# A change to a kernel

A Trainium2 kernel in raw Bass. Each change is traced through the code before it is run; then its result is given, and at the end why.

## The inputs

From the reference program:

~~~python
D_MODEL = 1024
BATCH = 1
SEQ = 256
DEPTH = 2
REL_BUCKETS = 32
REL_MAX_EXACT = 16
REL_MAX_DIST = 128
ATTN_HEADS = 8
GLA_HEADS = 4
GLA_DK = 64
GLA_DV = 128
GLA_RANK = 16
GLA_TAU = 16.0
GLA_CHUNK = 64
SWA_HEADS = ATTN_HEADS
SWA_KV_HEADS = 2
SWA_DH = 64
SWA_WINDOW = 128
MOBA_HEADS = ATTN_HEADS
MOBA_KV_HEADS = 2
MOBA_DH = 128
MOBA_BLOCK = 256
MOBA_TOPK = 3
MOBA_Q_CHUNK = 32
EPS = 1e-6
A_WIDTH = GLA_HEADS * GLA_DV
B_WIDTH = SWA_HEADS * SWA_DH
C_WIDTH = MOBA_HEADS * MOBA_DH
EVEN_WIDTH = A_WIDTH + B_WIDTH
EVEN_SPLITS = (GLA_HEADS * GLA_DK, GLA_HEADS * GLA_DK, A_WIDTH, GLA_RANK, A_WIDTH,
               B_WIDTH, SWA_KV_HEADS * SWA_DH, SWA_KV_HEADS * SWA_DH, B_WIDTH)
EVEN_COLS = 2832
ODD_SPLITS = (C_WIDTH, MOBA_KV_HEADS * MOBA_DH, MOBA_KV_HEADS * MOBA_DH, C_WIDTH)
ODD_COLS = 2560
N_EVEN = (DEPTH + 1) // 2
N_ODD = DEPTH // 2
PLE_DIM = 256
N_EVEN_2 = (DEPTH + 1) // 2
N_ODD_2 = DEPTH // 2
DA_HEADS = 4
DA_HEAD_DIM = 64
ROPE_THETA = 500000.0
def setup_inputs(seed=0):
    out = dict(first_inputs(seed))
    for name, value in second_inputs(seed + 1).items():
        if name != "x":
            out[name + "_2"] = value
    for name, value in third_inputs(seed + 2).items():
        if name != "x":
            out[name + "_3"] = value
    return out
def setup_inputs(seed=0):
    import zlib
    import numpy as np
    out = dict(_drawn_inputs(seed))
    spreads = {}
    factors = {'c_ln_b_2': 2.748,
     'attn_norm_g_3': 2.7,
     'mla_q_norm_g_3': 8.0,
     'mla_kv_norm_g_3': 8.0,
     'ffn_norm_g_3': 4.087,
     'final_norm_g_3': 2.979}
    for name, (base, spread) in spreads.items():
        noise = np.random.default_rng([zlib.crc32(name.encode()), seed]).standard_normal(out[name].shape)
        drawn = base * np.exp(spread * noise) if base else spread * noise
        out[name] = jnp.asarray(drawn.astype(out[name].dtype))
    for name, factor in factors.items():
        out[name] = (out[name] * factor).astype(out[name].dtype)
    return out
~~~

## The kernel

This version passes the check below. Parts that the changes do not touch are left out, as marked.

~~~python
import concourse.bass as bass
from concourse import mybir
F32 = mybir.dt.float32
F32R = mybir.dt.float32r
I32 = mybir.dt.int32
U32 = mybir.dt.uint32
ALU = mybir.AluOpType
ACT = mybir.ActivationFunctionType
AX_X = mybir.AxisListType.X
ENG = mybir.EngineType
ds = bass.ds
P = 128
D = 1024
KT = D // P
SEQ = 256
NT = SEQ // P
META = 16
# ... lines 18 to 24 left out
FG = FF // (2 * P)
# ... lines 26 to 39 left out
WORK = 9216
# ... lines 41 to 43 left out
SCR = WORK - D
# ... lines 45 to 60 left out
class Prog:
# ... lines 62 to 64 left out
        self.chunk = self.again = 0
# ... lines 66 to 68 left out
        other.chunk, other.again = self.chunk, AHEAD + MOE_CHUNKS
        return other
    def tell(self, ins, sem):
        ins.then_inc(sem, 1)
        self.sent[sem.num] = self.sent.get(sem.num, 0) + 1
    def told(self, sem):
        return sem, self.sent[sem.num]
    def next(self, sem, by=1):
        self.passed[sem.num] = self.passed.get(sem.num, 0) + by
        return sem, self.passed[sem.num]
    def step(self, ins):
        self.tell(ins, self.own)
    def join(self):
        self.e.wait_ge(*self.told(self.own))
def last_layer(X):
    return 1 + NEXP + (NEXP if X.again else 0)
class Flow:
    def __init__(self, nc, name):
# ... lines 87 to 89 left out
        self.high_made, self.split, self.used = sem("high_made"), sem("split"), sem("used")
        self.silu, self.acted, self.act_turned = sem("silu"), sem("acted"), sem("act_turned")
        self.act_high, self.act_low = sem("act_high"), sem("act_low")
# ... lines 93 to 108 left out
class Kernel:
# ... lines 110 to 114 left out
        self.high = buf("high", [P, RING, CHUNK], F32R)
        self.low = buf("low", [P, RING, CHUNK], F32R)
        self.consts = buf("consts", [P, N_CONST])
        self.cols = buf("cols", [P, N_COLS])
        self.rows = buf("rows", [P, N_ROWS])
        self.wide = buf("wide", [P, 2, D])
# ... lines 121 to 127 left out
        self.mixT = tuple(nc.alloc_sbuf_tensor_at(f"mixT_{name}", [P, 4, SEQ], F32R, offset=mix_at + 16 * SEQ * n)
                          for n, name in enumerate(("high", "low")))
        work_at = nc.sbuf_base
        self.work = buf("work", [P, WORK])
# ... lines 132 to 135 left out
        self.small = buf("small", [P, 256])
        self.both_gains = self.small[:, 224:240]
        self.ps = nc.alloc_psum_tensor("ps", [P, 8, 512], F32)
# ... lines 139 to 144 left out
        self.main = Flow(nc, "chunk")
# ... lines 146 to 151 left out
    def col(self, name, k):
# ... lines 153 to 173 left out
def stream_part(k, flow, first, last, offset):
    sp, stream = k.nc.sync, k.a["stream"]
    def load(n, turn):
        for half in range(2):
            if type(turn) is not int or n >= RING:
                sp.wait_ge(flow.split, turn * (2 * RING) + (2 * (n - RING) + half + 1))
            cols = slice(half * HALF, (half + 1) * HALF)
            sp.dma_start(k.ring[:, n % RING, cols], stream[turn * RING + (n + offset), half, :, :]).then_inc(
# ... lines 182 to 194 left out
def split_high(A, k, flow, c, i=0, halves=(0, 1)):
    slot = c % RING
    for half in halves:
        cols = slice(half * HALF, (half + 1) * HALF)
# ... lines 199 to 201 left out
        A.e.copy(k.high[:, slot, cols], k.ring[:, slot, cols]).then_inc(flow.high_made, 1)
def split_low(V, k, flow, c, i=0, halves=(0, 1)):
    slot = c % RING
    for half in halves:
        cols = slice(half * HALF, (half + 1) * HALF)
        V.e.wait_ge(flow.high_made, i * (2 * RING) + (2 * c + half + 1))
        V.e.tensor_tensor(k.low[:, slot, cols], k.ring[:, slot, cols], k.high[:, slot, cols].bitcast(F32),
                          ALU.subtract).then_inc(flow.split, 1)
def wait_split(T, flow, c, i=0):
    T.e.wait_ge(flow.split, i * (2 * RING) + (2 * c + 2))
def weights(k, c, lo, n):
    slot = c % RING
    return k.high[:, slot, lo:lo + n], k.low[:, slot, lo:lo + n]
def times(T, out, x, w, start, stop, **more):
    T.e.matmul(out, x[0], w[0], start=start, stop=False, **more)
    T.e.matmul(out, x[0], w[1], start=False, stop=False, **more)
    return T.e.matmul(out, x[1], w[0], start=False, stop=stop, **more)
def high_times(T, out, x, w, start, **more):
    T.e.matmul(out, x[0], w[0], start=start, stop=False, **more)
    T.e.matmul(out, x[0], w[1], start=False, stop=False, **more)
def low_times(T, out, x, w, stop, **more):
    return T.e.matmul(out, x[1], w[0], start=False, stop=stop, **more)
def wait_high(T, k, short=0):
    T.e.wait_ge(k.s["parts_high"], T.passed[k.s["parts_low"].num] - short)
def wait_low(T, k, short=0):
    T.e.wait_ge(k.s["parts_low"], T.passed[k.s["parts_low"].num] - short)
def split_high_next(A, k, c, halves=(0, 1)):
    if c < k.n_chunks + A.again:
        split_high(A, k, k.main, c, 0, halves)
def split_low_next(V, k, c, halves=(0, 1)):
# ... lines 232 to 234 left out
    step = 2 if sum(tiles) <= 256 else 1
    return [range(k0, min(k0 + step, k_tiles)) for k0 in range(0, k_tiles, step)]
def turn_pe(T, k, src, tiles, k_tiles, freed="parts_low", at=0):
    width = sum(tiles)
    banks = turn_banks(tiles, k_tiles)
    for b, ks in enumerate(banks):
        if b >= 4:
            T.e.wait_ge(*T.next(k.s[freed]))
        for n, kt in enumerate(ks):
            col = n * width
# ... lines 245 to 255 left out
def turn_act(A, k, tiles, k_tiles, high, gain=None, at=0, k0=0):
    width = sum(tiles)
    for b, ks in enumerate(turn_banks(tiles, k_tiles)):
        A.e.wait_ge(*A.next(k.s["turned"]))
        for n, kt in enumerate(ks):
            g = gain_of(k, gain, k0 + kt)
            ins = A.e.activation(high[:, kt, 0:width], k.ps[:, at + b % 4, n * width:(n + 1) * width], ACT.Copy,
                                 scale=g)
        A.tell(ins, k.s["parts_high"])
def turn_dve(V, k, tiles, k_tiles, dst, gain=None, at=0, k0=0):
    width = sum(tiles)
    high, low = dst
# ... lines 268 to 276 left out
def preload(A, k, func):
    A.e.activation(k.small[0:1, 218:219], k.small[0:1, 216:217], func)
def newton(V, k, out, var, scratch, done=None):
    V.e.wait_ge(*V.next(k.s["root"]))
# ... lines 281 to 287 left out
def scale_of(k):
    return k.small[:, 46:48]
def first_scale_of(k):
    return k.small[:, 50:52]
def var_of(k):
    return k.small[:, 44:46]
def squares_of(k, n):
    return k.small[:, 36 + 4 * n:40 + 4 * n]
def gained_of(k):
    return k.area(0, NT, D)
# ... lines 298 to 305 left out
def turn_pair(T, k, b, turned="turned"):
    turn_columns(T, k, b, 0)
    T.tell(turn_columns(T, k, b, 1), k.s[turned])
def turn_first(T, k, turned="turned"):
    turn_pair(T, k, 0, turned)
    turn_pair(T, k, 1, turned)
def turn_last(T, k, t, turned="turned"):
# ... lines 313 to 317 left out
    turn_dve(V, k, TWO, 4, k.xT, gain, at=4)
def turn_last_dve(V, k, gain):
    turn_dve(V, k, TWO, 4, tuple(part[:, 4:8, :] for part in k.xT), gain, at=6, k0=4)
def first_products(T, k, sem, bank):
    c = T.chunk
    high, low = k.xT
    parts = k.s["parts_low"]
# ... lines 325 to 354 left out
    for b in range(2):
        T.next(parts)
# ... lines 357 to 363 left out
def first_chunk_pe(T, k):
    T.tell(first_products(T, k, k.s["added"], 0), k.main.used)
    T.chunk += 1
def first_pairs_pe(T, k, tiles):
    c = T.chunk
    high, low = k.xT
    wait_split(T, k.main, c)
    T.e.wait_ge(k.s["evac"], T.next(k.s["evac"], N_OUT)[1] - 1)
    def terms(t, kt):
        x = (high[:, kt, t * P:(t + 1) * P], low[:, kt, t * P:(t + 1) * P])
        return T, k.ps[:, 0, t * CW:(t + 1) * CW], x, weights(k, c, kt * CW, CW)
    for b in range(4):
        T.next(k.s["parts_low"])
        wait_high(T, k)
        for t in range(NT):
# ... lines 379 to 381 left out
            for kt in (2 * b, 2 * b + 1):
                high_times(*terms(t, kt), t == 0 and kt == 0, skip_group_check=True)
        wait_low(T, k)
        for t in range(NT):
            for kt in (2 * b, 2 * b + 1):
                ins = low_times(*terms(t, kt), kt == KT - 1, skip_group_check=True)
# ... lines 388 to 391 left out
    T.chunk += 1
def square_act(A, k, half):
    cols = slice(half * 512, (half + 1) * 512)
    for t in range(NT):
# ... lines 396 to 401 stand in the diff
def roots_act(A, k, twice):
    if twice:
        A.e.wait_ge(*A.next(k.s["gained"]))
        for t in range(NT):
            ins = A.e.activation(k.mix[:, t, :], gained_of(k)[:, t, :], ACT.Square,
                                 accum_out=squares_of(k, 1)[:, t:t + 1])
        A.tell(ins, k.s["squared"])
        root_act(A, k, first_scale_of(k))
    root_act(A, k, scale_of(k))
def deferred_act(A, k, gain, sem, first, last, twice=False, start=False):
    turn_act(A, k, TWO, 4, k.xT[0], gain, at=4)
# ... lines 413 to 415 left out
    A.step(square_act(A, k, 0))
    preload(A, k, ACT.Sqrt)
# ... lines 418 to 420 left out
    else:
        A.e.wait_ge(*A.next(sem, last))
    A.join()
    A.tell(square_act(A, k, 1), k.s["squared"])
# ... lines 425 to 429 left out
def scaled(A, k):
    A.e.wait_ge(*A.next(k.s["scaled"]))
def mean_dve(V, k):
    ss, var = squares_of(k, 0), var_of(k)
    V.e.wait_ge(*V.next(k.s["squared"]))
    V.step(V.e.tensor_tensor(var, ss[:, 0:2], ss[:, 2:4], ALU.add))
    V.join()
    V.tell(V.e.tensor_scalar(var, var, 1.0 / D, 1e-6, ALU.mult, ALU.add), k.s["var_made"])
    return var, k.small[:, 48:50]
def scale_h_dve(V, k):
    var, tmp = mean_dve(V, k)
    newton(V, k, scale_of(k), var, tmp, k.s["scaled"])
    return scale_of(k)
def scale_twice_dve(V, k, ahead=None):
    gained, r1, r = gained_of(k), first_scale_of(k), scale_of(k)
    V.e.wait_ge(*V.next(k.s["final_loaded"], 16))
    for t in range(NT):
        ins = V.e.tensor_tensor(gained[:, t, :], k.h[:, t, :], k.wide[:, 0, :], ALU.mult)
    V.tell(ins, k.s["gained"])
    var, tmp = mean_dve(V, k)
# ... lines 450 to 453 left out
    V.e.wait_ge(*V.next(k.s["squared"]))
# ... lines 455 to 458 left out
    V.tell(V.e.tensor_scalar(var, var, 1.0 / D, 1e-6, ALU.mult, ALU.add), k.s["var_made"])
    newton(V, k, r, var, tmp)
    V.join()
    V.tell(V.e.tensor_tensor(r, r, r1, ALU.mult), k.s["scaled"])
    V.e.wait_ge(*V.told(k.s["gained"]))
    for t in range(NT):
        V.step(V.e.tensor_scalar(k.h[:, t, :], gained[:, t, :], r1[:, t:t + 1], None, ALU.mult))
def load_row_act(A, k, name):
    at = WIDE_ROWS.index(name)
    A.e.dma_start(k.wide[:, 0, :], k.a["wide_rows"][:, at * D:(at + 1) * D].to_broadcast([P, D])).then_inc(
# ... lines 469 to 471 left out
def meta_square_act(A, k):
    A.e.wait_ge(k.s["spatial_loaded"], 64)
    A.tell(A.e.activation(k.work[0:META, 6144 + D:6144 + 2 * D], meta_of(k), ACT.Square,
                          accum_out=k.small[0:META, 52:53]), k.s["squared"])
def meta_var_dve(V, k):
    V.e.wait_ge(*V.next(k.s["squared"]))
    V.tell(V.e.tensor_scalar(k.small[0:META, 53:54], k.small[0:META, 52:53], 1.0 / D, 1e-6, ALU.mult, ALU.add),
           k.s["var_made"])
def meta_root_act(A, k):
    A.e.wait_ge(*A.next(k.s["var_made"]))
# ... lines 482 to 487 left out
def meta_products_pe(T, k, c, kts):
    for kt in kts:
        w = weights(k, c, kt * CW, CW)
        T.e.matmul(k.ps[0:3 * META, 2, 0:CW], k.metaT[:, kt, :], w[0], start=(kt == 0), stop=False,
                   skip_group_check=True)
        ins = T.e.matmul(k.ps[0:META, 2, 0:CW], k.metaT[:, kt, 0:META], w[1], start=False, stop=(kt == KT - 1),
                         skip_group_check=True)
    return ins
def meta_sum_dve(V, k, n, mat, width=CW):
# ... lines 497 to 505 left out
def meta_parts_dve(V, k):
    scaled_rows = k.work[:, 6144 + D:6144 + D + KT * META].rearrange("p (k m) -> p k m", k=KT)
    high, low = k.metaT[:, :, 0:META], k.metaT[:, :, 2 * META:3 * META]
# ... lines 509 to 516 left out
def units_signalled(u):
    return 2 * FG + FG * (u - 1) if u else 0
# ... lines 519 to 521 left out
        self.n, self.i, self.e, self.first, self.last = n, i, n // FG, n % FG == 0, n % FG == FG - 1
        self.up = (c0 + 3 * n - 1 if n else c0, c0 + 3 * n if n else c0 + 1)
        self.down = c0 + 3 * n + 1
        self.units = units_signalled(u0) + n
        self.hidden = k.ps[:, 4 + par, :].rearrange("p (m w) -> p m w", m=2)
        self.bank, self.turned = k.ps[:, 4 + par, :], k.ps[:, 6 + par, 0:2 * P]
        self.act = k.area(SWI, 2, 2 * P)[:, par, :]
        self.silu = k.area(SWI + 512, 2, 2 * P)[:, par, :]
        self.parts = tuple(part[:, 2 * P * par:2 * P * (par + 1)] for part in k.smallT)
# ... lines 531 to 540 left out
def hidden_of(k):
    return (k.area(SWI + 512, 2, SEQ), k.ps[:, 4:6, :].rearrange("p f (m w) -> p f m w", m=2),
            tuple(part[:, 0:512].rearrange("p (f s) -> p f s", f=2) for part in k.smallT))
def scale_rows(k):
    return k.area(SWI, SEQ), k.area(SWI + 256, NT, P)
def dense_pe(T, k, u):
    high, low = k.xT
    flow, c0 = k.main, T.chunk
    acts = hidden_of(k)[2]
    sem, parts = k.s["added"], k.s["parts_low"]
    def products(f, c, m, kts):
        for kt in kts:
            ins = times(T, k.ps[:, 4 + f, m * SEQ:(m + 1) * SEQ], weights(k, c, kt * CW + m * P, P),
                        (high[:, kt, 0:SEQ], low[:, kt, 0:SEQ]), m == 0 and kt == 0, kt == KT - 1,
                        skip_group_check=True)
# ... lines 556 to 566 left out
    def first():
# ... lines 568 to 580 left out
        for b in range(2):
            T.next(parts)
# ... lines 583 to 594 left out
    def sums(f, t, half, c, start=False, stop=False):
        return times(T, k.ps[:, 2 * t + half, :], tuple(part[:, f, t * P:(t + 1) * P] for part in acts),
                     weights(k, c, f * D + half * 512, 512), start, stop, skip_group_check=True)
    def down(f, c, i, start):
        T.e.wait_ge(flow.act_low, i * 2 + (units_signalled(u) + f + 1))
# ... lines 600 to 603 left out
    def turn_round(i, start=False):
        T.e.wait_ge(flow.acted, i * 2 + (units_signalled(u) + 1))
# ... lines 606 to 609 left out
        T.e.wait_ge(flow.acted, i * 2 + (units_signalled(u) + 2))
# ... lines 611 to 622 left out
        turn_round(i)
    i, c = FG - 2, c0 + 3 * FG - 1
    T.e.wait_ge(flow.acted, i * 2 + (units_signalled(u) + 1))
    up(0, c - 3)
# ... lines 627 to 632 stand in the diff
    T.e.wait_ge(flow.act_low, (FG - 1) * 2 + (units_signalled(u) + 1))
    for t in range(NT):
        sums(0, t, 0, c)
    T.e.wait_ge(flow.act_low, (FG - 1) * 2 + (units_signalled(u) + 2))
    for t in range(NT):
        T.tell(sums(1, t, 0, c, stop=True), k.s["ffn_made"])
    sums(0, 0, 1, c)
# ... lines 640 to 651 stand in the diff
def skip_split_low(V, k, flow, c, i=0):
    if type(i) is not int or c < k.n_chunks + V.again:
        split_low(V, k, flow, c, i)
def dense_act(A, k, u):
    flow, c0 = k.main, A.chunk
    places, sums, (high, low) = hidden_of(k)
    def silu(f, i):
        A.e.wait_ge(flow.act_turned, i * 2 + (units_signalled(u) + f + 1))
# ... lines 660 to 670 stand in the diff
    skip_split(A, k, flow, c0 + 1 + AHEAD)
    with k.nc.Fori(0, FG - 1, engines=(ENG.Activation,)) as i:
        parts(0, i)
        silu(1, i)
        skip_split(A, k, flow, c0 + 2 + AHEAD, i)
        parts(1, i)
# ... lines 677 to 680 left out
    parts(0, FG - 1, True)
    parts(1, FG - 1, True)
    skip_split(A, k, flow, c0 + 3 * FG - 1 + AHEAD)
    A.chunk += FFN_CHUNKS
def dense_dve(V, k, u):
    flow, c0 = k.main, V.chunk
    places, sums, (high, low) = hidden_of(k)
    spread, diagonal = scale_rows(k)
    def scale(f, i, c):
        V.e.wait_ge(flow.used, i * RING + c + 1)
        V.e.tensor_tensor(places[:, f, :], sums[:, f, 0, :], spread, ALU.mult).then_inc(flow.act_turned, 1)
# ... lines 692 to 700 stand in the diff
        ins = V.e.tensor_scalar(diagonal[:, t, :], k.const("ident"), scale_of(k)[:, t:t + 1], None, ALU.mult)
    V.tell(ins, k.s["diagonal"])
    skip_split_low(V, k, flow, c0 + AHEAD)
    V.e.wait_ge(*V.next(k.s["scale_spread"]))
    V.step(V.e.tensor_copy(spread, k.ps[:, 6, 0:SEQ]))
    V.join()
    scale(0, 0, c0)
    gate(0, 0)
    skip_split_low(V, k, flow, c0 + 1 + AHEAD)
    with k.nc.Fori(0, FG - 1, engines=(ENG.DVE,)) as i:
        scale(1, i, c0 + 1)
        parts(0, i)
        skip_split_low(V, k, flow, c0 + 2 + AHEAD, i)
        gate(1, i)
        parts(1, i)
        scale(0, i + 1, c0 - 1)
        skip_split_low(V, k, flow, c0 + 3 + AHEAD, i)
        gate(0, i + 1)
# ... lines 719 to 726 stand in the diff
    if t and half:
        V.e.wait_ge(k.main.used, V.chunk)
    else:
        V.e.wait_ge(*V.next(k.s["ffn_made"]))
    cols = slice(half * 512, (half + 1) * 512)
    V.tell(V.e.scalar_tensor_tensor(k.h[:, t, cols], k.ps[:, 2 * t + half, :], scale_of(k)[:, t:t + 1],
                                    k.h[:, t, cols], ALU.mult, ALU.add), k.s["ffn_added"])
# ... lines 734 to 743 left out
def stats(k):
    return tuple(k.small[:, at:at + 32].rearrange("p (h t) -> p h t", t=NT) for at in (64, 96, 128))
def attended(T, k):
    T.e.wait_ge(k.s["outed"], T.passed[k.s["outed"].num])
def wait_product(X, k, n, n_all, made):
    if n < n_all - 1:
        X.e.wait_ge(*X.next(made))
# ... lines 751 to 794 left out
    def __init__(self, heads, keys, q, kk, values, blocks, scale, bias, out, dv, score, prob, outs, meta=None,
                 sink=None, gate=None, paired=False, turned=None, inverse=None):
# ... lines 797 to 799 left out
        self.scale, self.bias, self.out, self.dv, self.sink, self.gate = scale, bias, out, dv, sink, gate
# ... lines 801 to 829 left out
        bank, at = self.outs[h % 2]
# ... lines 831 to 843 left out
    bank, at = a.prob[h % 2]
    n = 0
    for t in range(NT):
        for col in a.whole(t):
# ... lines 848 to 854 left out
def step_pe(T, k, a, s):
    scores_pe(T, k, a, s)
    h = s - 2
    if h >= 0:
# ... lines 859 to 862 left out
        for t in range(NT):
            out = a.got(k, h)[:, t * a.dv:(t + 1) * a.dv]
            last = len(a.blocks) - NT + t
# ... lines 866 to 882 left out
    for b, lo, hi in ((0, 0, SEQ), (1, 0, SEQ), (2, P, SEQ)):
# ... lines 884 to 919 left out
    bank, at = a.prob[h % 2]
# ... lines 921 to 965 left out
def mask_dve(V, k, a, s):
# ... lines 967 to 974 left out
    V.e.wait_ge(*V.told(k.s["masked_l"]))
# ... lines 976 to 1007 left out
def set_up_sync(k):
    a, s, e, sp = k.a, k.s, Even(k), k.nc.sync
    x = a["x"].rearrange("b (t p) d -> p (b t) d", p=P)
    def chunk_half(c, half):
        cols = slice(half * HALF, (half + 1) * HALF)
        sp.dma_start(k.ring[:, c, cols], a["stream"][c, half, :, :]).then_inc(k.main.landed[c][half], 16)
    sp.dma_start(k.h[:, :, 0:512], x[:, :, 0:512]).then_inc(s["x_first"], 16)
    chunk_half(0, 0)
    sp.dma_start(k.h[:, :, 512:1024], x[:, :, 512:1024]).then_inc(s["x_last"], 16)
    chunk_half(0, 1)
    for c in range(1, RING):
        for half in range(2):
            chunk_half(c, half)
    sp.dma_start(k.small[:, 200:202].bitcast(I32), a["positions"]).then_inc(s["params"], 16)
    sp.dma_start(k.rows[:, :], a["rows"].to_broadcast([P, N_ROWS])).then_inc(s["params"], 16)
    sp.dma_start(e.up, a["gla_up"]).then_inc(s["params"], 16)
    sp.dma_start(e.b_up, a["gla_b"].to_broadcast([P, 256])).then_inc(s["params"], 16)
    bucket = k.logit[0:33, :, :, :].rearrange("p a t k -> p a (t k)")
    for kind in range(2):
        sp.dma_start(bucket[:, kind, 0:512], a["buckets"][:, kind * 512:(kind + 1) * 512]).then_inc(s["params"], 16)
    sp.wait_ge(s["masked"], 1)
    sp.dma_start(k.small[0:32, 192:200], a["rel_bias"]).then_inc(s["params"], 16)
    sp.dma_start(k.consts[:, P:N_CONST], a["consts"][:, P:N_CONST]).then_inc(s["params"], 16)
# ... lines 1031 to 1062 left out
        cols = slice(kind * 8 * BIAS, (kind + 1) * 8 * BIAS)
# ... lines 1064 to 1073 left out
def chunk_pe(T, k, m, tiles, after=None, within=None, bank=None):
    c = T.chunk
    high, low = k.xT
# ... lines 1077 to 1097 left out
def evac_act(A, k, dst, m, func=None, at=None, r=None, bank=None):
# ... lines 1099 to 1108 left out
def half_pe(T, k, n, part, fresh=False):
    c, t, bank = T.chunk, n % NT, n % 3
    high, low = k.xT
    if part == 0:
        wait_split(T, k.main, c)
        if n >= 3:
            T.e.wait_ge(*T.next(k.s["added"]))
# ... lines 1116 to 1135 left out
def half_dve(V, k, n, banks=None):
    t, cols = n % NT, slice(512 * (n // 2 % 2), 512 * (n // 2 % 2 + 1))
# ... lines 1138 to 1144 left out
def last_halves_pe(T, k, router=False, fresh=True):
    added = k.s["added"]
    for n in (4, 5, 6):
        for part in range(2):
            half_pe(T, k, n, part, fresh and n == 4)
    T.e.wait_ge(added, T.passed[added.num] + 2)
# ... lines 1151 to 1155 left out
    for part in range(2):
        half_pe(T, k, 7, part)
def last_halves_dve(V, k, c, gain, banks=None):
# ... lines 1159 to 1165 left out
def head_rms_act(A, k, heads):
    n = NT * heads
    A.e.wait_ge(*A.next(k.s["var_made"]))
    A.tell(A.e.activation(k.small[:, 20:20 + n], k.small[:, 12:12 + n], ACT.Sqrt), k.s["root"])
def head_rms_dve(V, k, buf, heads, gain, factor):
# ... lines 1171 to 1173 left out
    ss, r, tmp = k.small[:, 12:12 + n], k.small[:, 20:20 + n], k.small[:, 28:28 + n]
# ... lines 1175 to 1178 left out
    V.tell(V.e.tensor_scalar(ss, ss, 1.0 / P, 1e-6, ALU.mult, ALU.add), k.s["var_made"])
# ... lines 1180 to 1187 left out
class Even:
    def __init__(self, k):
        self.pr = pr = k.tokens(0, 2816)
        wide = k.wide[:, :, :].rearrange("p t d -> p (t d)")
# ... lines 1192 to 1213 left out
    def swa(self, k):
        bias, sinks, pr = bias_of(k), k.row("sinks"), self.pr
# ... lines 1216 to 1232 left out
    c, (high, low) = T.chunk, k.xT
# ... lines 1234 to 1240 left out
    for j, (t, half) in enumerate(order):
# ... lines 1242 to 1284 left out
def gla_scores_pe(T, k, g):
# ... lines 1286 to 1293 left out
    for n in range(3):
        t, lo = n // 2, 64 * (n % 2)
# ... lines 1296 to 1300 left out
def gla_out_pe(T, k, g):
# ... lines 1302 to 1307 left out
    for pair, blocks in ((0, (2, 3)), (1, (2, 3)), (0, (1,)), (1, (1,))):
        for n in blocks:
            t, lo = n // 2, 64 * (n % 2)
            for h in (2 * pair, 2 * pair + 1):
                ins = T.e.matmul(g.out(k, h)[lo:lo + 64, t * P:(t + 1) * P],
                                 g.qeT[rows_of(h), pair, n * 64:(n + 1) * 64],
                                 g.state[rows_of(h), n - 1, pair * P:(pair + 1) * P], start=False, stop=True,
                                 skip_group_check=True)
# ... lines 1316 to 1384 left out
    evac_act(A, k, g.pr, 0, r=r)
# ... lines 1386 to 1392 left out
    A.step(A.e.activation(g.t1, g.t1, ACT.Exp, scale=-1.0))
    A.join()
    A.tell(A.e.activation(g.t1, g.t1, ACT.Ln, bias=1.0), s["logged"])
    evac_act(A, k, g.pr, 1, r=r)
# ... lines 1397 to 1399 left out
    evac_act(A, k, g.pr, 2, r=r)
# ... lines 1401 to 1403 left out
    A.e.activation(g.t2, g.b, ACT.Exp, scale=-1.0)
# ... lines 1405 to 1408 left out
    evac_act(A, k, g.pr, 3, r=r)
# ... lines 1410 to 1412 left out
    evac_act(A, k, g.pr, 4, at=2048, r=r)
    split_high_next(A, k, 7)
    evac_act(A, k, g.pr, 5, at=2304, r=r)
    split_high_next(A, k, 8)
    evac_act(A, k, g.pr, 6, at=2560, r=r)
# ... lines 1418 to 1442 left out
    turn_act(A, k, TWO, 4, k.xT[0], at=1)
# ... lines 1444 to 1451 left out
def even_dve(V, k):
    g, ps, s = Even(k), k.ps, k.s
# ... lines 1454 to 1457 left out
    V.e.wait_ge(*V.told(s["scaled"]))
# ... lines 1459 to 1483 left out
    V.e.wait_ge(*V.told(s["cleared"]))
# ... lines 1485 to 1504 left out
    view, ss, rr, tmp = (out.rearrange("p t (h e) -> p t h e", h=4), k.small[:, 12:20], k.small[:, 20:28],
                         k.small[:, 28:36])
# ... lines 1507 to 1512 left out
    V.tell(V.e.tensor_scalar(ss, ss, 1.0 / P, 1e-6, ALU.mult, ALU.add), s["var_made"])
    jobs_dve(V, k, g.swa_jobs, SWA_BANKS, range(2))
    V.e.wait_ge(*V.told(s["var_made"]))
# ... lines 1516 to 1528 left out
    V.chunk = 11
# ... lines 1530 to 1546 left out
    turn_dve(V, k, TWO, 4, k.xT, at=1)
    gate_dve(V, k, g, 10)
    V.e.wait_ge(*V.told(s["outed"]))
    for half in range(2):
# ... lines 1551 to 1572 left out
        bias, pr = bias_of(k), self.pr
# ... lines 1574 to 1604 left out
        chunk_pe(T, k, m, TWO, lambda t, m=m: after(m, t), lambda m=m: turn_heads(m))
# ... lines 1606 to 1634 left out
        evac_act(A, k, o.pr, m, ACT.Silu, r=r)
# ... lines 1636 to 1638 left out
        evac_act(A, k, o.pr, m, r=r)
    split_high_next(A, k, c0 + 8)
    jobs_act(A, k, o.jobs, (2,), range(1))
    evac_act(A, k, o.pr, 6, r=r)
# ... lines 1643 to 1648 left out
        evac_act(A, k, o.pr, m, r=r)
# ... lines 1650 to 1679 left out
        for part in range(2):
# ... lines 1681 to 1687 left out
    V.chunk = c0 + 10
# ... lines 1689 to 1737 left out
    ang, turns, part = (k.wide[:, 1, at:at + 16].rearrange("p (t f) -> p t f", t=NT) for at in (832, 880, 896))
# ... lines 1739 to 1809 left out
        self.both = k.area(4096, NT, 4, 256).rearrange("p t h (c e) -> p t h c e", c=2)
# ... lines 1811 to 1842 left out
        chunk_pe(T, k, n, TWO, bank=2 if n == 2 else None)
# ... lines 1844 to 1856 left out
        chunk_pe(T, k, n, TWO, lambda t, n=n: step_pe(T, k, a, 2 * (n - 5) + t))
# ... lines 1858 to 1864 left out
    turn_pe(T, k, k.mix_tile, TWO, 4, at=5)
# ... lines 1866 to 1868 left out
        for part in range(2):
            half_pe(T, k, n, part, n == 0)
    T.e.wait_ge(*T.next(k.s["conv_low"]))
    last_halves_pe(T, k, fresh=False)
# ... lines 1873 to 1882 left out
        evac_act(A, k, m.pr, n, r=r, bank=2 if n == 2 else None)
# ... lines 1884 to 1886 left out
    evac_act(A, k, m.pr, 4, r=r)
# ... lines 1888 to 1894 left out
    evac_act(A, k, m.pr, 10, r=r)
    head_rms_act(A, k, 4)
    plain_act(A, k, zT[:, :, 2:258], 3)
    evac_act(A, k, m.pr, 11, r=r)
    turn_act(A, k, TWO, 4, k.xT[0], at=5)
# ... lines 1900 to 2422 left out
def moe_pe(T, k, flow, c0, u0, read=None):
# ... lines 2424 to 2454 left out
    def first_up(g, j, made):
# ... lines 2456 to 2463 left out
        T.e.wait_ge(flow.part_low, made)
# ... lines 2465 to 2472 left out
    def down(g, c, i, last=False):
        wait_split(T, flow, c, i)
        T.e.wait_ge(flow.act_low, g.count())
# ... lines 2476 to 2521 left out
    for j in range(2):
        made = T.next(flow.part_low)[1]
        T.e.wait_ge(flow.part_high, made)
# ... lines 2525 to 2528 left out
    for e in SUMMED:
        for half in range(2):
            made = T.next(flow.part_low)[1]
            for n, part in enumerate(out_parts(k, e, half)):
                T.e.wait_ge((flow.part_high, flow.part_low)[n], made)
# ... lines 2534 to 2542 left out
def moe_act(A, k, flow, c0, u0, read=None):
    m, ps, more = Moe(k), k.ps, None
    def high(u, bank, n):
        A.e.wait_ge(*A.next(flow.product))
        for kt in range(4 * n, 4 * n + 4):
            ins = A.e.activation(slot_tokens(k, u)[0][:, kt, :], ps[:, bank, (kt % 4) * P:(kt % 4 + 1) * P], ACT.Copy,
                                 scale=k.col("ffn1", kt))
        A.tell(ins, flow.part_high)
    def gates(n):
        A.e.wait_ge(*A.next(flow.w_turned))
        if n > SUMMED[0]:
            A.e.wait_ge(*A.told(flow.gates_made))
# ... lines 2555 to 2562 left out
    def parts(g):
        A.e.wait_ge(flow.act_turned, g.count())
        A.e.copy(g.parts[0], g.turned).then_inc(flow.act_high, 1)
# ... lines 2566 to 2568 left out
    def beside(e, r):
# ... lines 2570 to 2574 left out
        if e == NEXP - 1 and r == NEXP + 2:
            A.e.wait_ge(*A.told(flow.gates_made))
# ... lines 2577 to 2609 left out
def moe_dve(V, k, flow, c0, u0, gates, place, read=None):
# ... lines 2611 to 2619 left out
    def low(u, bank, n):
# ... lines 2621 to 2650 left out
    def add(rank, t):
        if (rank, t) == (0, 0):
            V.e.wait_ge(*V.next(k.s["rank_rows"], 16 * 2 * NT))
        gate = (k.small[:, 214:216], k.small[:, 212:214])[rank]
        V.step(V.e.scalar_tensor_tensor(k.h[:, t, :], m.ranked(rank, t), gate[:, t:t + 1], k.h[:, t, :], ALU.mult,
                                        ALU.add))
        V.join()
# ... lines 2658 to 2660 left out
    def parts(g):
        V.e.wait_ge(flow.act_high, g.count())
        V.e.tensor_tensor(g.parts[1], g.turned, g.parts[0].bitcast(F32), ALU.subtract).then_inc(flow.act_low, 1)
# ... lines 2664 to 2694 left out
    if read is not None:
        V.e.wait_ge(*V.told(k.s["routed"]))
# ... lines 2697 to 2856 left out
def evac3_act(A, k, b3, m, mat=None, width=CW):
    A.e.wait_ge(k.main.used, A.chunk + 1)
    for t in range(NT):
        ins = A.e.activation(b3.pr[:, t, m * CW:(m + 1) * CW], k.ps[:, m % 2, t * CW:(t + 1) * CW], ACT.Copy,
                             scale=scale_of(k)[:, t:t + 1])
# ... lines 2862 to 2876 left out
def index_act(A, k, b3, heads):
    for h in heads:
# ... lines 2879 to 2881 left out
        A.tell(A.e.activation(b3.relu[h % 2], k.ps[:, INDEX_BANKS[h % 3], 0:sum(b3.keys)], ACT.Relu,
                              scale=64 ** -0.5), k.s["relu_made"])
def index_dve(V, k, b3, heads):
    for h in heads:
        V.e.wait_ge(*V.next(k.s["relu_made"]))
        if h:
            V.e.wait_ge(*V.told(k.s["idx_added"]))
# ... lines 2889 to 2898 left out
def choose_dve(V, k, b3, s):
    at = (0, b3.keys[0])
    if s == 0:
        V.join()
        V.e.wait_ge(*V.told(k.s["idx_added"]))
# ... lines 2904 to 2924 left out
def small_norm_act(A, k, b3):
    ss, r = k.small[:, 12:17], k.small[:, 20:25]
    preload(A, k, ACT.Sqrt)
    A.e.wait_ge(*A.told(k.s["evac"]))
# ... lines 2929 to 2936 left out
    A.e.wait_ge(*A.next(k.s["var_made"]))
    A.tell(A.e.activation(r, ss, ACT.Sqrt), k.s["root"])
def small_norm_dve(V, k, b3):
    ss, r, tmp = k.small[:, 12:17], k.small[:, 20:25], k.small[:, 28:33]
    V.tell(V.e.memset(ss, 1.0), k.s["ones_set"])
    V.e.wait_ge(*V.next(k.s["squared"]))
# ... lines 2943 to 2990 left out
def half3_pe(T, k, n, kts, base):
    c, t, bank = T.chunk, n % NT, HALF3_BANKS[n]
    parts = k.mixT if n < 4 else tuple(half[:, 4:8, :] for half in k.xT)
    if 0 in kts:
        wait_split(T, k.main, c)
        if n >= 2 and n != 6:
            T.e.wait_ge(*T.next(k.s["added"]))
# ... lines 2998 to 3012 left out
def last_halves3_pe(T, k, base):
    added = k.s["added"]
# ... lines 3015 to 3018 left out
    T.e.wait_ge(added, T.passed[added.num] + 2)
# ... lines 3020 to 3022 left out
def between_pe(T, k, b3, mla, dsa):
    c, evac = T.chunk, k.s["evac"]
    high, low = k.xT
# ... lines 3026 to 3130 left out
def block3_act(A, k):
# ... lines 3132 to 3175 left out
    def step(s):
        inverse_act(A, k, mla, s)
        exp_act(A, k, mla, s)
        spread_act(A, k, mla, s)
        pair_act(A, k, mla, s)
# ... lines 3181 to 3200 left out
    for t in range(NT):
        ins = A.e.activation(b3.pr[:, t, 9 * CW:10 * CW], k.ps[:, 1, t * CW:(t + 1) * CW], ACT.Copy,
                             scale=scale_of(k)[:, t:t + 1])
# ... lines 3204 to 3210 left out
    A.tell(A.e.copy(b3.prm[:, 992:992 + CW], k.ps[2 * META:3 * META, 2, 0:CW]), k.s["meta_wide"])
# ... lines 3212 to 3223 left out
    A.chunk += 2
    split_high_next(A, k, c0 + 16)
    split_high_next(A, k, c0 + 17)
    A.chunk += 2
# ... lines 3228 to 3246 stand in the diff
    evac = V.passed[k.s["evac"].num]
    V.next(k.s["evac"], N_IN3)
    split_low_next(V, k, c0 + 3)
    meta_sum_dve(V, k, 0, 0, 224)
# ... lines 3251 to 3310 left out
    half_dve(V, k, 3, HALF3_BANKS)
    pair_dve(V, k, dsa, 10)
    split_low_next(V, k, c0 + 16)
# ... lines 3314 to 3331 stand in the diff
    def store(e):
        G.e.wait_ge(flow.kept, turn * (NEXP - 1) + e + 1)
        G.e.dma_start(k.expert_rows[e * SLOTS:(e + 1) * SLOTS, :], m.out(e)).then_inc(k.s["expert_stored"], 16)
    G.e.wait_ge(k.s["scattered"], 16 * 2 * NT)
    for e in range(first, NEXP):
# ... lines 3337 to 3340 left out
        elif not turn:
# ... lines 3342 to 3355 left out
def clear_rows_pool(G, k):
    zero = k.mix[:, 1, :]
    G.e.wait_ge(k.s["ffn_added"], 1)
# ... lines 3359 to 3380 left out
def block3_pool(G, k):
# ... lines 3382 to 3405 left out
    rope3(G, k, meta[:, :, 224:736], 8, 32, NT, scratch)
    G.e.wait_ge(k.s["evac"], evac + 8)
    for t in range(NT):
        G.join()
# ... lines 3410 to 3415 stand in the diff
    more = block2_pe(T, k)
    over = T.other_way()
    with k.nc.If(more == 0):
        after_experts_pe(T, k)
# ... lines 3420 to 3450 left out
def gpsimd_program(k):
    G = Prog(k.nc.gpsimd, k.steps["pool"])
    angles_pool(G, k)
    sinks_pool(G, k)
# ... lines 3455 to 3461 stand in the diff
    stream_part(k, k.main, RING, part, 0)
    sp.wait_ge(k.s["routed"], 1)
    more = overflow(k, ENG.SP)
    with k.nc.If(more == 0):
        stream_part(k, k.main, part, k.n_chunks, 0)
        store_rows_sync(k)
    with k.nc.Else():
# ... lines 3469 to 3477 stand in the diff
    scalar_program(k)
    vector_program(k)
    gpsimd_program(k)
    sync_program(k)
def shape_constants():
# ... lines 3483 to 3516 left out
    for kind, window in enumerate((256, 128)):
# ... lines 3518 to 3521 left out
def weight_stream(w):
    import numpy as np
    def wide(a):
        n = -(-a.shape[1] // CW)
        full = np.zeros((D, n * CW), a.dtype)
# ... lines 3527 to 3576 left out
    parts = [
# ... lines 3578 to 3617 left out
def host_arrays(inputs):
    import numpy as np
    w = {name: np.asarray(a) for name, a in inputs.items()}
    parts = weight_stream(w)
# ... lines 3622 to 3636 left out
~~~

## The check

Each version is built for the chip and then run in the instruction-level simulator with its race detector on. The run must end, and the outputs must be finite and agree with the reference within bounds. A version can fail by a data race, a semaphore race, a deadlock, NaN or inf, wrong values, a read of memory that it has not written, or a refusal by the build. The simulator fills memory that was never written with NaN and refuses most reads of bytes that still belong to an earlier tile. The race detector takes semaphore waits and drains, with what follows from them, as order. Queue order serves between TensorE's matmuls and transposes, except in the row-tile case below; on another engine it does not order a compute instruction's write after an earlier compute instruction's read, whatever the distance. It also counts as data races, when nothing orders them, two engines on one PSUM bank and 32-partition quadrant, reads included; two matmuls from different row tiles of one tiling mode into one bank and quadrant; and two Pool instructions in which different Q7 cores both read or both write the same 16 partitions, the cores being counted from each operand's start partition. A wait on an engine's compute instruction covers its earlier compute instructions. Most reads of SBUF or PSUM bytes last written under another tensor's name are refused, padding included.

## Change 1, to the kernel above

~~~diff
--- before.py
+++ after.py
@@ -396,6 +396,94 @@
         ins = A.e.activation(k.work[:, SCR + t * 512:SCR + (t + 1) * 512], k.h[:, t, cols], ACT.Square,
                              accum_out=squares_of(k, 0)[:, 2 * half + t:2 * half + t + 1])
     return ins
+def last_squares(k):
+    return k.small[:, 36:41]
+def last_root_act(A, k, t, col):
+    A.join()
+    A.tell(A.e.activation(scale_of(k)[:, t:t + 1], last_squares(k)[:, col:col + 1], ACT.Sqrt, scale=1.0 / D,
+                          bias=first_scale_of(k)[:, t:t + 1]), k.s["root"])
+def last_square_act(A, k, t, lo, n, col, place):
+    A.e.wait_ge(*A.next(k.s["ffn_added"]))
+    return A.e.activation(k.work[:, SCR + place:SCR + place + n], k.h[:, t, lo:lo + n], ACT.Square,
+                          accum_out=last_squares(k)[:, col:col + 1])
+def last_store_act(A, k, t):
+    cols = slice(512 * (1 - t), 512 * (2 - t))
+    out = k.out.rearrange("b (t p) d -> p (b t) d", p=P)
+    A.e.wait_ge(*A.next(k.s["gained"]))
+    scaled(A, k)
+    A.step(A.e.activation(k.h[:, t, cols], gained_of(k)[:, t, 0:512], ACT.Copy, scale=scale_of(k)[:, t:t + 1]))
+    A.join()
+    A.e.dma_start(out[:, t, cols], k.h[:, t, cols]).then_inc(k.s["out_stored"], 16)
+def last_act(A, k):
+    preload(A, k, ACT.Sqrt)
+    A.tell(last_square_act(A, k, 0, 0, 512, 0, 0), k.s["squared"])
+    A.step(last_square_act(A, k, 0, 512, 512, 1, 512))
+    A.e.wait_ge(*A.next(k.s["var_made"]))
+    last_root_act(A, k, 0, 1)
+    A.tell(last_square_act(A, k, 1, 0, 512, 2, 0), k.s["squared"])
+    last_store_act(A, k, 0)
+    A.tell(last_square_act(A, k, 1, 512, 256, 3, 512), k.s["squared"])
+    A.step(last_square_act(A, k, 1, 768, 256, 4, 768))
+    A.e.wait_ge(*A.next(k.s["var_made"]))
+    last_root_act(A, k, 1, 4)
+    last_store_act(A, k, 1)
+def last_out_dve(V, k, t, lo, n):
+    if lo + n == D and t:
+        V.e.wait_ge(k.main.used, V.chunk)
+    else:
+        V.e.wait_ge(*V.next(k.s["ffn_made"]))
+    V.tell(V.e.scalar_tensor_tensor(k.h[:, t, lo:lo + n], k.ps[:, 2 * t + lo // 512, lo % 512:lo % 512 + n],
+                                    k.small[:, 56 + t:57 + t], k.h[:, t, lo:lo + n], ALU.mult, ALU.add),
+           k.s["ffn_added"])
+def last_scale_dve(V, k, t, col):
+    mean, half_var = k.small[:, 60 + t:61 + t], var_of(k)[:, t:t + 1]
+    r, tmp = scale_of(k)[:, t:t + 1], k.small[:, 48 + t:49 + t]
+    V.e.wait_ge(*V.next(k.s["root"]))
+    V.e.scalar_tensor_tensor(half_var, last_squares(k)[:, col:col + 1], -0.5 / D, mean, ALU.mult, ALU.add)
+    V.step(V.e.reciprocal(r, r))
+    V.join()
+    V.step(V.e.scalar_tensor_tensor(tmp, r, r, half_var, ALU.mult, ALU.mult))
+    V.join()
+    V.tell(V.e.scalar_tensor_tensor(r, tmp, 1.5, r, ALU.add, ALU.mult), k.s["scaled"])
+def last_final_dve(V, k, t):
+    cols = slice(512 * t, 512 * (t + 1))
+    V.e.wait_ge(*V.told(k.s["scaled"]))
+    V.tell(V.e.scalar_tensor_tensor(k.h[:, t, cols], k.h[:, t, cols], scale_of(k)[:, t:t + 1], k.wide[:, 0, cols],
+                                    ALU.mult, ALU.mult), k.s["final_done"])
+def last_dve(V, k):
+    mean, half_mean = first_scale_of(k), k.small[:, 60:62]
+    ss = last_squares(k)
+    V.step(V.e.tensor_copy(k.small[:, 56:58], scale_of(k)))
+    V.join()
+    V.e.wait_ge(*V.next(k.s["final_loaded"], 16))
+    last_out_dve(V, k, 0, 0, 512)
+    last_out_dve(V, k, 0, 512, 512)
+    V.e.wait_ge(*V.next(k.s["squared"]))
+    V.tell(V.e.tensor_scalar(mean[:, 0:1], ss[:, 0:1], 1.0 / D, 1e-6, ALU.mult, ALU.add), k.s["var_made"])
+    V.step(V.e.tensor_scalar(half_mean[:, 0:1], ss[:, 0:1], -0.5 / D, -0.5e-6, ALU.mult, ALU.add))
+    last_out_dve(V, k, 1, 0, 512)
+    V.join()
+    last_scale_dve(V, k, 0, 1)
+    last_final_dve(V, k, 0)
+    last_out_dve(V, k, 1, 512, 256)
+    last_out_dve(V, k, 1, 768, 256)
+    V.e.wait_ge(*V.next(k.s["squared"], 2))
+    V.step(V.e.tensor_scalar(k.small[:, 62:63], ss[:, 2:3], 1.0 / D, 1e-6, ALU.mult, ALU.add))
+    V.step(V.e.tensor_scalar(k.small[:, 63:64], ss[:, 2:3], -0.5 / D, -0.5e-6, ALU.mult, ALU.add))
+    V.join()
+    V.tell(V.e.scalar_tensor_tensor(mean[:, 1:2], ss[:, 3:4], 1.0 / D, k.small[:, 62:63], ALU.mult, ALU.add),
+           k.s["var_made"])
+    V.step(V.e.scalar_tensor_tensor(half_mean[:, 1:2], ss[:, 3:4], -0.5 / D, k.small[:, 63:64], ALU.mult, ALU.add))
+    V.join()
+    last_scale_dve(V, k, 1, 4)
+    last_final_dve(V, k, 1)
+def last_gains_pool(G, k):
+    G.e.wait_ge(k.s["final_loaded"], 48)
+    for t, added in enumerate((4 + 2, 4 + 3)):
+        cols = slice(512 * (1 - t), 512 * (2 - t))
+        G.e.wait_ge(k.s["ffn_added"], added)
+        G.tell(G.e.tensor_tensor(gained_of(k)[:, t, 0:512], k.h[:, t, cols], k.wide[:, 0, cols], ALU.mult),
+               k.s["gained"])
 def root_act(A, k, out):
     A.e.wait_ge(*A.next(k.s["var_made"]))
     A.tell(A.e.activation(out, var_of(k), ACT.Sqrt), k.s["root"])
@@ -627,6 +715,9 @@
     T.e.wait_ge(flow.acted, i * 2 + (units_signalled(u) + 2))
     up(1, c - 2)
     wait_split(T, flow, c - 1)
+    if u > 0:
+        last_sums_pe(T, k, u, c)
+        return
     T.tell(down(0, c - 1, i, False), k.s["units_read"])
     down(1, c - 1, i, False).then_inc(flow.used, 1)
     wait_split(T, flow, c)
@@ -640,12 +731,39 @@
     T.tell(sums(1, 0, 1, c, stop=True), k.s["ffn_made"])
     sums(0, 1, 1, c)
     T.e.wait_ge(*T.next(k.s["ffn_added"], 2))
-    if u == 0:
-        turn_first(T, k)
-        T.next(parts, 2)
+    turn_first(T, k)
+    T.next(parts, 2)
     sums(1, 1, 1, c, stop=True).then_inc(flow.used, 1)
     T.chunk += FFN_CHUNKS
     T.next(k.s["ffn_added"], 2)
+def last_units(k):
+    return tuple(part[:, 0:2, :] for part in k.mixT)
+def last_sums_pe(T, k, u, c):
+    units, made = (hidden_of(k)[2], last_units(k)), k.main.act_low
+    def add(unit, t, lo, n, stop=False):
+        x = tuple(part[:, unit % 2, t * P:(t + 1) * P] for part in units[unit // 2])
+        return times(T, k.ps[:, 2 * t + lo // 512, lo % 512:lo % 512 + n], x,
+                     weights(k, c - 1 + unit // 2, unit % 2 * D + lo, n), False, stop, skip_group_check=True)
+    for unit in range(2):
+        T.e.wait_ge(made, (FG - 2) * 2 + (units_signalled(u) + unit + 1))
+        for t, lo in ((0, 0), (0, 512), (1, 0)):
+            add(unit, t, lo, 512)
+    wait_split(T, k.main, c)
+    T.e.wait_ge(made, (FG - 1) * 2 + (units_signalled(u) + 1))
+    for lo in (0, 512):
+        add(2, 0, lo, 512)
+    T.e.wait_ge(made, (FG - 1) * 2 + (units_signalled(u) + 2))
+    for lo in (0, 512):
+        T.tell(add(3, 0, lo, 512, stop=True), k.s["ffn_made"])
+    add(2, 1, 0, 512)
+    T.tell(add(3, 1, 0, 512, stop=True), k.s["ffn_made"])
+    for unit in range(3):
+        add(unit, 1, 512, 256)
+    T.tell(add(3, 1, 512, 256, stop=True), k.s["ffn_made"])
+    add(0, 1, 768, 256)
+    add(1, 1, 768, 256).then_inc(k.main.used, 1)
+    add(2, 1, 768, 256)
+    add(3, 1, 768, 256, stop=True).then_inc(k.main.used, 1)
 def skip_split(A, k, flow, c, i=0):
     if type(i) is not int or c < k.n_chunks + A.again:
         split_high(A, k, flow, c, i)
@@ -660,11 +778,12 @@
         A.e.activation(places[:, f, :], places[:, f, :], ACT.Silu).then_inc(flow.silu, 1)
     def parts(f, i, last=False):
         A.e.wait_ge(flow.acted, i * 2 + (units_signalled(u) + f + 1))
-        if last and f == 0:
+        if last and u == 0 and f == 0:
             A.e.wait_ge(*A.next(k.s["units_read"]))
-        else:
+        elif not last or u == 0:
             A.e.wait_ge(flow.used, i * RING + (c0 + 1 + last))
-        A.e.copy(high[:, f, :], places[:, f, :]).then_inc(flow.act_high, 1)
+        to = last_units(k)[0] if last and u > 0 else high
+        A.e.copy(to[:, f, :], places[:, f, :]).then_inc(flow.act_high, 1)
     A.next(k.s["scaled"])
     skip_split(A, k, flow, c0 + AHEAD)
     silu(0, 0)
@@ -692,9 +811,9 @@
     def gate(f, i):
         V.e.wait_ge(flow.silu, i * 2 + (units_signalled(u) + f + 1))
         V.e.tensor_tensor(places[:, f, :], sums[:, f, 1, :], places[:, f, :], ALU.mult).then_inc(flow.acted, 1)
-    def parts(f, i):
+    def parts(f, i, to=(high, low)):
         V.e.wait_ge(flow.act_high, i * 2 + (units_signalled(u) + f + 1))
-        V.e.tensor_tensor(low[:, f, :], places[:, f, :], high[:, f, :].bitcast(F32), ALU.subtract).then_inc(
+        V.e.tensor_tensor(to[1][:, f, :], places[:, f, :], to[0][:, f, :].bitcast(F32), ALU.subtract).then_inc(
             flow.act_low, 1)
     V.e.wait_ge(*V.told(k.s["scaled"]))
     for t in range(NT):
@@ -719,8 +838,8 @@
         skip_split_low(V, k, flow, c0 + 4 + AHEAD, i)
     scale(1, FG - 1, c0)
     gate(1, FG - 1)
-    parts(0, FG - 1)
-    parts(1, FG - 1)
+    for f in range(2):
+        parts(f, FG - 1, last_units(k) if u > 0 else (high, low))
     skip_split_low(V, k, flow, c0 + 3 * FG - 1 + AHEAD)
     V.chunk += FFN_CHUNKS
 def dense_out_dve(V, k, t, half):
@@ -3228,19 +3347,7 @@
     load_row_act(A, k, "final3")
     deferred_act(A, k, "ffn3", k.s["added"], 6, 8)
     dense_act(A, k, last_layer(A))
-    A.e.wait_ge(*A.next(k.s["ffn_added"], 2))
-    A.step(square_act(A, k, 0))
-    preload(A, k, ACT.Sqrt)
-    A.e.wait_ge(*A.next(k.s["ffn_added"], 2))
-    A.join()
-    A.tell(square_act(A, k, 1), k.s["squared"])
-    root_act(A, k, scale_of(k))
-    out = k.out.rearrange("b (t p) d -> p (b t) d", p=P)
-    gained = gained_of(k)
-    scaled(A, k)
-    A.step(A.e.activation(k.h[:, 1, :], gained[:, 1, :], ACT.Copy, scale=scale_of(k)[:, 1:2]))
-    A.join()
-    A.e.dma_start(out[:, 1, :], k.h[:, 1, :]).then_inc(k.s["out_stored"], 16)
+    last_act(A, k)
 def block3_dve(V, k):
     b3 = Third(k)
     c0 = V.chunk
@@ -3314,18 +3421,7 @@
     last_halves_dve(V, k, c0 + 17, "ffn3", HALF3_BANKS)
     scale_h_dve(V, k)
     dense_dve(V, k, last_layer(V))
-    gained = gained_of(k)
-    V.e.wait_ge(*V.next(k.s["final_loaded"], 16))
-    for half in range(2):
-        cols = slice(half * 512, (half + 1) * 512)
-        for t in range(NT):
-            dense_out_dve(V, k, t, half)
-        V.e.wait_ge(*V.told(k.s["ffn_added"]))
-        for t in range(NT):
-            V.step(V.e.tensor_tensor(gained[:, t, cols], k.h[:, t, cols], k.wide[:, 0, cols], ALU.mult))
-    r = scale_h_dve(V, k)
-    V.e.wait_ge(*V.told(k.s["scaled"]))
-    V.tell(V.e.tensor_scalar(k.h[:, 0, :], gained[:, 0, :], r[:, 0:1], None, ALU.mult), k.s["final_done"])
+    last_dve(V, k)
 def gathers_pool(G, k, turn):
     m, flow, r, first = Moe(k), k.main, Route(k), 1 - turn
     product = turn * MOE_PRODUCTS
@@ -3410,6 +3506,7 @@
         rope3(G, k, b3.pr[:, t:t + 1, 1536:2048], 8, 32, t, scratch)
     G.join()
     G.tell(G.e.memset(k.small[0:1, 223:224], 0.0), k.s["pool_roped"])
+    last_gains_pool(G, k)
 def tensor_program(k):
     T = Prog(k.nc.tensor, None)
     block1_pe(T, k)
@@ -3455,7 +3552,7 @@
     clear_rows_pool(G, k)
     experts_pool(G, k)
     block3_pool(G, k)
-    G.e.wait_ge(k.s["out_stored"], 32)
+    G.e.wait_ge(k.s["out_stored"], 64)
 def sync_program(k):
     sp, part = k.nc.sync, k.moe_at + MOE_CHUNKS + AHEAD
     set_up_sync(k)
@@ -3469,9 +3566,11 @@
         stream_part(k, k.main, k.moe_at, k.n_chunks, -AHEAD - MOE_CHUNKS)
         store_rows_sync(k)
 def store_rows_sync(k):
-    k.nc.sync.wait_ge(k.s["final_done"], 1)
-    k.nc.sync.dma_start(k.out.rearrange("b (t p) d -> p (b t) d", p=P)[:, 0, :], k.h[:, 0, :]).then_inc(
-        k.s["out_stored"], 16)
+    sp, out = k.nc.sync, k.out.rearrange("b (t p) d -> p (b t) d", p=P)
+    for t in range(NT):
+        cols = slice(t * 512, (t + 1) * 512)
+        sp.wait_ge(k.s["final_done"], t + 1)
+        sp.dma_start(out[:, t, cols], k.h[:, t, cols]).then_inc(k.s["out_stored"], 16)
 def whole_program(nc, args, out):
     k = Kernel(nc, args, out)
     tensor_program(k)
~~~

### Trace

1. Hunks in order.
- New helpers after `square_act`: ACT, DVE and Pool tail code on `k.small` 36:41, 44:52, 56:58, 60:64, `k.work` from `SCR`, `k.h`, `gained_of`, and the semaphores `ffn_added`, `squared`, `var_made`, `root`, `scaled`, `gained`, `final_done`, `out_stored`.
- `dense_pe`: for `u > 0` it calls `last_sums_pe` and returns. The `u == 0` guard around `turn_first` goes.
- `last_units`, `last_sums_pe`: banks 0 to 3, `mixT[:, 0:2]`, chunks c-1 and c, `ffn_made`, `used`.
- `dense_act` and `dense_dve`: the last two units go to `mixT` when `u > 0`.
- `block3_act`, `block3_dve`: old tail replaced by `last_act`, `last_dve`; `block3_pool`: `last_gains_pool` added at its end.
- `out_stored` goes from 32 to 64. `store_rows_sync` stores two halves.

2. Units and weights. The old code used chunk c-1 for group FG-2 and chunk c for group FG-1. In `add`, units 0 and 1 take `c - 1` with `hidden_of` parts, and units 2 and 3 take `c` with `last_units`. The weight offset `unit % 2 * D + lo` matches the old `f * D + half * 512`. Columns 0:512 of t=1 get units 0, 1, 2, 3. Columns 512:768 and 768:1024 get `range(3)` then 3, and 0, 1, 2, 3. Every product is there once, so the arithmetic is complete.

3. Does removing ACT's wait leave a write under a read? With `last and u > 0` the copy goes to `last_units(k)[0]`, not to `high`, so the PE reads of units 0 and 1 from `smallT` are undisturbed. The earlier PE readers of `mixT` (`half3_pe`, n < 4) lie before the dense products, and ACT waits on `flow.acted`, which follows PE's `used` through DVE. Each unit writes all 256 columns under the `mixT` names before PE waits on `act_low`. This closes.

4. Could the late `used` increment stall anyone? DVE `scale(1, FG - 1, c0)` waits for `(FG-1)*RING + c0 + 1`. With three chunks a trip that is c0+3FG-2 = c-1, reached by `up(1, c - 2)` before `last_sums_pe`. The skipped ACT waits were the ones needing chunk c-1. `units_read` loses its tell and its `next` together for `u > 0`. No cycle shows.

5. `ffn_made` by number. Layer 0 tells it three times: twice in the t loop and once after `sums(1, 0, 1, c, stop=True)`. DVE consumes three, since `t and half` uses `used`. In the new tail PE tells at 4 and 5 (t=0, lo 0 and 512), 6 (t=1, lo 0) and 7 (t=1, lo 512, n 256). DVE's calls take 4, 5, 6, 7. For the fifth, `lo + n == D and t` holds with 768+256, so it waits for `used`. For (1, 512, 256), `lo + n` is 768, so it waits only for `ffn_made` 7.

6. Which bank does each part use? The index is `2 * t + lo // 512`, column `lo % 512`.
- t=0: banks 0 and 1. PE finishes with bank 0 before telling 4 and with bank 1 before telling 5, and never returns to either.
- t=1, lo 0: bank 2, finished before telling 6.
- t=1, lo 512: bank 3, columns 0:256.
- t=1, lo 768: 2 + 768//512 = 3, so bank 3 again, columns 256:512.
`k.ps` is `[P, 8, 512]` F32, and 512 fp32 make exactly one 2 KiB bank.

7. Is DVE's read of bank 3 ordered against PE's later writes there? After `T.tell(add(3, 1, 512, 256, stop=True), k.s["ffn_made"])` PE goes straight to `add(0, 1, 768, 256)`, then `add(1, ...)`, `add(2, ...)`, `add(3, ...)`. These are twelve matmuls into `k.ps[:, 3, 256:512]` with no wait between. DVE, released by value 7, runs `scalar_tensor_tensor` reading `k.ps[:, 3, 0:256]`. The output and the read both span all 128 partitions, so all four quadrants are shared. Nothing on PE waits for `ffn_added` 8, and DVE waits for nothing later than 7. The Trainium skill's PSUM page states that a TensorE write and a VectorE read of one bank and quadrant collide even at disjoint columns. The columns being apart therefore does not help, and the pair stays unordered.

8. Did the old code avoid this? It told `ffn_made` only for whole 512-column banks, and `turn_first` came after a wait on `ffn_added`. Splitting bank 3 in two is new.

9. `ffn_added` counts: layer 0 leaves 4. DVE adds five, reaching 9. ACT takes them one at a time (5 to 9) in the same tile order. Pool waits for 6 before reading h[0, 512:1024] and for 7 before h[1, 0:512], which matches the writes. Pool touches only SBUF.

10. `squared` is told after columns 0, 2 and 3, and DVE takes 1 then 2. `var_made`, `root` and `scaled` are told twice and taken twice. Columns 1 and 4 are covered: ACT's `last_root_act` joins after the `A.step`, and DVE reads them after `root`. The variance is (first part)/D + 1e-6 as bias plus the remaining part times 1/D, and `half_var` is -0.5 times that. The Newton form r(1.5 - 0.5 var r²) is right.

11. Stores: t=0 has DVE finish 0:512 and ACT 512:1024. t=1 has DVE 512:1024 and ACT 0:512. Four DMAs give 64. DVE overwrites h only after `root`, which follows ACT's squares. ACT's scratch at `SCR` is reused after `last_root_act`'s join. `final_loaded` 48 depends on lines left out.

12. Forecast: the run has no visible cycle and the values would be right, but DVE's read of bank 3 columns 0:256 and PE's writes to bank 3 columns 256:512 are unordered, on every schedule as the detector judges order. A PSUM bank conflict is expected to be reported first.

Verdict before the run: it fails with a data race (chance of passing: 3 in 100).

### Result

The version failed with a data race.

~~~text
PsumBankConflict: PSUM bank conflict (core 0): DVE READ(ps) and the earlier PE WRITE(ps) both use PSUM bank 3, partitions 0-31, and nothing orders them: the earlier instruction is PE instruction #10527 and engine DVE is only synchronized with PE instructions through #10515.
Prior Instruction I-8663 :  PE Matmult out=[dt.float32@ps_set+1792:[[4096, 128], [1, 256]]] in=[dt.float32r@high_set+3840:[[6144, 128], [1, 256]], dt.float32r@mixT_low_50_set+384:[[1024, 128], [1, 128]]] start_tensor_calc=False stop_tensor_calc=True tile_size=(128, 128) tile_position=(0, 0)  update:S[chunk_used]++1
Current Instruction I-20710 : DVE TensorScalarPtr wait:S[ffn_made]>=7 out=[dt.float32@h_set+1536:[[2048, 128], [1, 256]]] in=[dt.float32@ps_set+1536:[[4096, 128], [1, 256]], dt.float32@small_set+57:[[256, 128], [1, 1]], dt.float32@h_set+1536:[[2048, 128], [1, 256]]] op0=AluOpType.mult reverse0=False op1=AluOpType.add reverse1=False apply_transpose=False is_tensor_scalar_addr=False is_scalar_tensor_tensor=True is_tensor_tensor_scan=False negate_second_output=False  update:S[ffn_added]++1
~~~

## Trying a fix

Step 7 found this fault. I-20710 is DVE's call `last_out_dve(V, k, 1, 512, 256)`, released by `ffn_made` 7; I-8663 is PE's closing `add(3, 1, 768, 256, stop=True)`. PE needs a wait for `ffn_added` 8 before its final twelve matmuls, which preserves the split.

~~~diff
--- before.py
+++ after.py
@@ -761,4 +761,5 @@
         add(unit, 1, 512, 256)
     T.tell(add(3, 1, 512, 256, stop=True), k.s["ffn_made"])
+    T.e.wait_ge(k.s["ffn_added"], 4 + 4)
     add(0, 1, 768, 256)
     add(1, 1, 768, 256).then_inc(k.main.used, 1)
~~~

Value 8 is DVE's fourth tail addition after layer 0's four, so its read of bank 3 ends before PE writes there again. `ffn_made` 7 goes out before the wait, and DVE, ACT and Pool need nothing later from PE to reach 8, so no cycle appears. Value 9 follows PE's last `used`. The remaining risk is a second fault that the conflict hid, in the `final_loaded` total or in columns of `small` that left-out lines use. Chance of passing: 83 in 100.

The patched version passed the check.

The run confirms that waiting for `ffn_added` 8 orders PE's later writes to bank 3 after DVE's read, with no deadlock or second fault; the patched version was not run on a chip. The patch cures the fault. It gives up the overlap of PE's last four `add` calls with DVE's earlier tail work. Units 0 to 2 of columns 768:1024 could instead come before `ffn_made` 7, leaving only unit 3 behind the wait; that order was not run.

## Why change 1 failed

The check text and the Trainium skill's PSUM page decide it: two engines on one bank and 32-partition quadrant conflict, disjoint columns included. Before the change, the last layer's DVE read of bank 3 at t=1 waited for `used`, which the closing `sums(1, 1, 1, c, stop=True)` raised. A chip would be exposed too: that page reports `PSUM_COLLISION`, status 1004 and mostly wrong data for a colliding reader.

The trace in hindsight. Step 7 decided it, with steps 5 and 6 supplying the wait value and the bank index. Step 8 holds that the old code signalled only whole banks and that splitting bank 3 is new, but it does not name what protected that bank in the last layer: the `used` wait. The `turn_first` that it cites ran only for `u == 0`. The trace named no second fault, and the run showed none. The patched version keeps the `mixT` units, the Pool gains, the five-column statistics and the four stores, so its pass supports steps 3, 9, 10 and 11. It also shows that the wait for `final_loaded` 48, left open in step 11, is met.

To carry over. When a change splits a PSUM result into column ranges so that an engine can read one early, check whether TensorE still writes the rest of that same bank and quadrant after the signal, with no wait that orders those writes after the read; disjoint columns give no protection.
